# A change to a kernel

A Trainium2 kernel in Tile. Each change is traced through the code before it is run; then its result is given, and at the end why.

## The inputs

From the reference program:

~~~python
D_MODEL = 1024
BATCH = 1
SEQ = 256
DEPTH = 2
N_A_LAYERS = DEPTH // 2
N_B_LAYERS = DEPTH - N_A_LAYERS
N_DENSE_LAYERS = (DEPTH + 1) // 2
N_MOE_LAYERS = DEPTH // 2
SB_HEADS = 16
SB_HEAD_DIM = D_MODEL // SB_HEADS
DIFF_HEADS = 8
DIFF_HEAD_DIM = D_MODEL // (2 * DIFF_HEADS)
DIFF_V_DIM = 2 * DIFF_HEAD_DIM
LAMBDA_INIT_STD = 0.1
ROPE_THETA = 500000.0
ROPE_DIM = DIFF_HEAD_DIM // 4
D_FF_DENSE = 2816
N_EXPERTS = 8
TOP_K = 2
D_FF_EXPERT = 3584
BLOCK = 128
RMS_EPS = 1e-5
kernel_name = "yoco_stickbreaking_diffattn_moe_trunk"
_drawn_inputs = setup_inputs
def setup_inputs(seed: int = 0) -> dict:
    key = jax.random.key(seed)
    ks = jax.random.split(key, 24)
    f32 = jnp.float32
    D = D_MODEL
    def w(k, shape, fan_in):
        return jax.random.normal(k, shape, f32) * (fan_in ** -0.5)
    def gain(k, shape):
        return 1.0 + 0.02 * jax.random.normal(k, shape, f32)
    kv_width = 2 * DIFF_HEADS * DIFF_HEAD_DIM + DIFF_HEADS * DIFF_V_DIM
    return {
        "x": jax.random.normal(ks[0], (BATCH, SEQ, D), f32),
        "sb_norm_g": gain(ks[1], (N_A_LAYERS, D)),
        "sb_w_qkv": w(ks[2], (N_A_LAYERS, D, 3 * SB_HEADS * SB_HEAD_DIM), D),
        "sb_w_o": w(ks[3], (N_A_LAYERS, SB_HEADS * SB_HEAD_DIM, D), SB_HEADS * SB_HEAD_DIM),
        "kv_norm_g": gain(ks[4], (D,)),
        "diff_w_kv": w(ks[5], (D, kv_width), D),
        "diff_norm_g": gain(ks[6], (N_B_LAYERS, D)),
        "diff_w_q": w(ks[7], (N_B_LAYERS, D, 2 * DIFF_HEADS * DIFF_HEAD_DIM), D),
        "diff_lambda_q1": LAMBDA_INIT_STD * jax.random.normal(ks[8], (N_B_LAYERS, DIFF_HEAD_DIM), f32),
        "diff_lambda_k1": LAMBDA_INIT_STD * jax.random.normal(ks[9], (N_B_LAYERS, DIFF_HEAD_DIM), f32),
        "diff_lambda_q2": LAMBDA_INIT_STD * jax.random.normal(ks[10], (N_B_LAYERS, DIFF_HEAD_DIM), f32),
        "diff_lambda_k2": LAMBDA_INIT_STD * jax.random.normal(ks[11], (N_B_LAYERS, DIFF_HEAD_DIM), f32),
        "diff_subln_g": gain(ks[12], (N_B_LAYERS, DIFF_V_DIM)),
        "diff_w_o": w(ks[13], (N_B_LAYERS, DIFF_HEADS * DIFF_V_DIM, D), DIFF_HEADS * DIFF_V_DIM),
        "ffn_norm_g": gain(ks[14], (DEPTH, D)),
        "dense_w_gate_up": w(ks[15], (N_DENSE_LAYERS, D, 2 * D_FF_DENSE), D),
        "dense_w_down": w(ks[16], (N_DENSE_LAYERS, D_FF_DENSE, D), D_FF_DENSE),
        "moe_w_router": w(ks[17], (N_MOE_LAYERS, D, N_EXPERTS), D),
        "moe_w_gate_up": w(ks[18], (N_MOE_LAYERS, N_EXPERTS, D, 2 * D_FF_EXPERT), D),
        "moe_w_down": w(ks[19], (N_MOE_LAYERS, N_EXPERTS, D_FF_EXPERT, D), D_FF_EXPERT),
        "final_norm_g": gain(ks[20], (D,)),
    }
def setup_inputs(seed=0):
    import zlib
    import numpy as np
    out = dict(_drawn_inputs(seed))
    spreads = {}
    factors = {'diff_norm_g': 2.787,
     'diff_lambda_k1': 8.0,
     'diff_lambda_q2': 8.0,
     'final_norm_g': 8.721,
     'diff_subln_g': 3.769}
    for name, (base, spread) in spreads.items():
        noise = np.random.default_rng([zlib.crc32(name.encode()), seed]).standard_normal(out[name].shape)
        drawn = base * np.exp(spread * noise) if base else spread * noise
        out[name] = __import__('jax').numpy.asarray(drawn.astype(out[name].dtype))
    for name, factor in factors.items():
        out[name] = (out[name] * factor).astype(out[name].dtype)
    return out
~~~

## The kernel

This version passes the check below. Parts that the changes do not touch are left out, as marked.

~~~python
import math
from contextlib import ExitStack
import numpy as np
import concourse.bass as bass
import concourse.tile as tile
from concourse import mybir
from concourse._compat import with_exitstack
F32 = mybir.dt.float32
F32R = mybir.dt.float32r
I32 = mybir.dt.int32
AF = mybir.ActivationFunctionType
ALU = mybir.AluOpType
AX = mybir.AxisListType
PSUM = bass.MemoryType.PSUM
D = 1024
S = 256
# ... lines 17 to 24 left out
_WIDTHS = [("ident", 128), ("mask_a", 128), ("mask_b", 128), ("neg_tri", 128), ("neg_one", 128), ("one", 128),
# ... lines 26 to 31 left out
def make_consts():
    c = np.zeros((128, N_CONST), np.float32)
    def put(name, a):
        lo, w = _COLS[name]
        c[:, lo:lo + w] = np.broadcast_to(a, (128, w))
    i = np.arange(128)
    put("ident", np.eye(128))
# ... lines 39 to 46 left out
    ang = np.arange(S, dtype=np.float32)[:, None] * inv[None, :].astype(np.float32)
    cos, sin = np.cos(ang), np.sin(ang)
    put("cos", np.concatenate([cos, cos], 1).reshape(2, 128, 16).transpose(1, 0, 2).reshape(128, 32))
    put("sin", np.concatenate([-sin, sin], 1).reshape(2, 128, 16).transpose(1, 0, 2).reshape(128, 32))
    e = np.arange(NE)
    put("less", (e[None, :] < e[:, None]).reshape(1, 64))
    return c
class Clockwork:
# ... lines 55 to 61 stand in the diff
        ready = sorted(x[:2] + (k,) for k, x in enumerate(self.due) if x[0] <= self.now)
        for _, n, _ in ready:
            k = next(k for k, x in enumerate(self.due) if x[1] == n)
            _, _, fn, a = self.due.pop(k)
            fn(*a)
    def flush(self):
        while self.due:
            self.tick()
class Stream:
    def __init__(self, nc, raws, parts, items):
        self.nc, self.raws, self.parts, self.items = nc, raws, parts, items
        self.raw, self.split = {}, {}
        self.loaded = self.done = self.used = 0
    def start(self, n=RAW_BUFS):
        while self.loaded < min(n, len(self.items)):
            self._load()
    def _load(self):
        if self.loaded < len(self.items):
            ap = self.items[self.loaded][0]
# ... lines 81 to 84 left out
    def _split(self):
        i, half = divmod(self.done, 2)
        t, by_column = self.raw[i], self.items[i][1]
        a, b = t.shape[1], t.shape[2]
        if by_column:
            b //= 2
            src = t[:, :, half * b:(half + 1) * b]
        else:
            a //= 2
            src = t[:, half * a:(half + 1) * a]
        hi = self.parts.tile([128, a, b], F32R, name="w_hi")
        lo = self.parts.tile([128, a, b], F32R, name="w_lo")
        self.nc.scalar.copy(hi, src)
        self.nc.vector.tensor_tensor(lo, src, hi.bitcast(F32), op=ALU.subtract)
        self.split[self.done] = (hi, lo)
        self.done += 1
        if half:
            del self.raw[i]
            self._load()
    def next(self, ahead=SPLIT_BUFS - 1):
        while self.done < min(self.used + 1 + ahead, 2 * len(self.items)):
            self._split()
        self.used += 1
        return self.split.pop(self.used - 1)
@with_exitstack
def trunk(ctx: ExitStack, tc: tile.TileContext, a, cst, out, dbg=None):
# ... lines 111 to 113 left out
    consts = ctx.enter_context(tc.tile_pool(name="consts", bufs=1))
    raws = ctx.enter_context(tc.tile_pool(name="raws", bufs=RAW_BUFS))
    parts = ctx.enter_context(tc.tile_pool(name="parts", bufs=SPLIT_BUFS))
    work = Clockwork()
    def up(w, col, width=512):
        v = w[:, col:col + width].rearrange("(c p) f -> p c f", p=128)
        n = 2048 // width
        return [(v[:, k:k + n], False) for k in range(0, 8, n)]
# ... lines 122 to 124 left out
            return [(v[:, :, n * 512:(n + 1) * 512], False) for n in range(2)]
        return [(v[:, k:k + 2], by_column) for k in range(0, rows // 128, 2)]
    wqkv, wo_a = a["sb_w_qkv"][0], a["sb_w_o"][0]
    wkv, wq, wo_b = a["diff_w_kv"], a["diff_w_q"][0], a["diff_w_o"][0]
    wgu, wd = a["dense_w_gate_up"][0], a["dense_w_down"][0]
    egu, ed = a["moe_w_gate_up"][0], a["moe_w_down"][0]
    f_chunks = [(f, min(512, FF - f)) for f in range(0, FF, 512)]
    def o_loads(w):
# ... lines 133 to 141 stand in the diff
            f, n = f_chunks[k]
            items += up(wgu, f, n) + up(wgu, FF + f, n)
# ... lines 144 to 150 stand in the diff
        order = [(e, f) for e in range(NE) for f in range(0, FE, 512)]
        for k in range(len(order) + 1):
            if k < len(order):
                e, f = order[k]
                r += up(egu[e], f) + up(egu[e], FE + f)
            if k:
                e, f = order[k - 1]
                r += down(ed[e], f, 512, False)
        return r
    items += moe_items()
    h = consts.tile([128, 2, D], F32)
# ... lines 162 to 164 left out
    ident_r = consts.tile([128, 128], F32R)
    mask_ra = consts.tile([128, 256], F32R)
    mask_rb = consts.tile([128, 256], F32R)
# ... lines 168 to 174 left out
    def const(name):
        lo, w = _COLS[name]
        return C[:, lo:lo + w]
    ident = const("ident")
# ... lines 179 to 182 left out
    W = Stream(nc, raws, parts, items)
# ... lines 184 to 186 left out
    nc.scalar.dma_start(ident, cst[:, :128])
# ... lines 188 to 200 left out
    def late_consts():
        p = zt()
        nc.tensor.transpose(p[:, :64], grow, ident[:64, :64])
        nc.vector.tensor_copy(gcol[:, 8:], p[:, 8:64])
        nc.scalar.copy(ident_r, ident)
        for k in range(2):
            nc.scalar.copy(mask_ra[:, k * 128:(k + 1) * 128], const("mask_a"))
            nc.scalar.copy(mask_rb[:, k * 128:(k + 1) * 128], const("mask_b"))
    rms = ctx.enter_context(tc.tile_pool(name="rms", bufs=2))
    def rsqrt(dst, ss, n, width):
        m = rms.tile([128, 16], F32, name="ms")
        nc.vector.tensor_scalar(m[:, :n], ss, 1.0 / width, EPS, op0=ALU.mult, op1=ALU.add)
        nc.gpsimd.tensor_tensor(dst, m[:, :n], half_neg[:, :n], op=ALU.pow)
    def row_scale(r, rq=None):
# ... lines 215 to 217 left out
        finish_scale(ss, r, rq)
    def squares(ss, n):
        for t in range(2):
            sq = rms.tile([128, 512], F32, name="sq", bufs=1)
            nc.scalar.activation(sq, h[:, t, n * 512:(n + 1) * 512], AF.Square, accum_out=ss[:, n, t:t + 1])
    def finish_scale(ss, r, rq=None):
        nc.vector.tensor_tensor(ss[:, 0], ss[:, 0], ss[:, 1], op=ALU.add)
        rsqrt(r, ss[:, 0], 2, D)
        if rq is not None:
            nc.vector.tensor_scalar(rq, r, 0.125, None, op0=ALU.mult)
    def new_r():
        return rms.tile([128, 2], F32, name="r"), rms.tile([128, 2], F32, name="rq")
    mm = ctx.enter_context(tc.tile_pool(name="mm", bufs=4, space=PSUM))
    zp = ctx.enter_context(tc.tile_pool(name="z", bufs=2, space=PSUM))
# ... lines 232 to 237 stand in the diff
        nc.tensor.matmul(p, xl, wh, start=False, stop=stop)
    def split_t(ps, src, dsts, c0, scale):
        p = ps()
        pv = p.rearrange("p (c n) -> p c n", c=2)
        for c in range(2):
            for t in range(2):
                nc.tensor.transpose(pv[:, c, t * 128:(t + 1) * 128], src(t, c), ident)
        for hi, lo, g in dsts:
            if g is None:
                nc.scalar.copy(hi[:, c0:c0 + 2], pv)
                nc.vector.tensor_tensor(lo[:, c0:c0 + 2], pv, hi[:, c0:c0 + 2].bitcast(F32), op=ALU.subtract)
                continue
            for c in range(2):
                col = gcol[:, g + scale * c:g + scale * c + 1]
# ... lines 252 to 257 stand in the diff
        for s in range(nsub):
            wh, wl = W.next()
            for t in range(2):
                for k in range(a_n):
# ... lines 262 to 274 stand in the diff
            if k:
                before_last()
            for n in range(2):
                for s in range(2):
                    wh, wl = W.next()
                    for t in range(2):
                        for j in range(2):
# ... lines 282 to 288 stand in the diff
                        nc.vector.tensor_tensor(hs, ps[n, t], hs, op=ALU.add)
                    between(n)
    xtp = ctx.enter_context(tc.tile_pool(name="xt", bufs=2))
    def new_xt():
        return (xtp.tile([128, 8, S], F32R, name="x_hi"), xtp.tile([128, 8, S], F32R, name="x_lo"))
    with ExitStack() as st:
        qk = st.enter_context(tc.tile_pool(name="qk_a", bufs=2))
        sc = st.enter_context(tc.tile_pool(name="sc_a", bufs=2))
        p = zt()
        nc.tensor.transpose(p[:, :32], grow0, ident[:32, :32])
# ... lines 299 to 327 stand in the diff
                pr, r0 = i // 2, 64 * (i % 2)
                z = zs[i] = zt()
                q_, k_ = qT[r0:r0 + 64, pr], kT[r0:r0 + 64, pr]
                nc.tensor.matmul(z.rearrange("p (a b) -> p a b", b=256)[:, :, :128], k_[:, :128],
                                 q_.rearrange("p (a b) -> p a b", b=128), start=True, stop=False,
                                 skip_group_check=True)
                nc.tensor.matmul(z[:, 128:256], k_[:, 128:], q_[:, 128:], start=False, stop=False,
                                 skip_group_check=True)
                nc.tensor.matmul(z[:, :256], ident_r, mask_ra, start=False, stop=False, skip_group_check=True)
                e = sc.tile([128, 384], F32, name="e")
                nc.scalar.activation(e, z[:, :384], AF.Abs)
                nc.scalar.activation(e, e, AF.Exp, scale=-1.0)
                nc.scalar.activation(e, e, AF.Ln, bias=1.0)
                sp = sps[i] = sc.tile([128, 384], F32, name="sp")
                nc.vector.scalar_tensor_tensor(sp, z[:, :384], 0.0, e, op0=ALU.max, op1=ALU.add)
            def weights(i):
                z, sp = zs.pop(i), sps.pop(i)
# ... lines 345 to 351 stand in the diff
                if i == 0:
                    ob[0] = op.tile([128, 512], F32, name="o0")
                    ob[1] = op.tile([128, 512], F32, name="o1")
                c = slice(i * 64, (i + 1) * 64)
                nc.tensor.matmul(ob[0][:, c], w[:, :128], v[:, 0, c], start=i == 0, stop=i == 7,
                                 skip_group_check=True)
                nc.tensor.matmul(ob[1][:, c], w[:, 256:384], v[:, 0, c], start=i == 0, stop=False,
                                 skip_group_check=True)
# ... lines 360 to 391 stand in the diff
        nc.sync.dma_start(dbg["h1"].rearrange("(t p) d -> p t d", p=128), h)
# ... lines 393 to 399 stand in the diff
            n_c = f_chunks[k][1] // 128
            for n in range(2):
                ps = [mm.tile([128, 512], F32, name="mm") for _ in range(2)]
                for s in range(n_c // 2):
                    wh, wl = W.next()
                    for t in range(2):
                        for j in range(2):
# ... lines 407 to 413 stand in the diff
                after(n)
        def turn_f(sg, ht, hl, q):
            split_t(zt, lambda t, c: sg[:, t, (2 * q + c) * 128:(2 * q + c + 1) * 128],
                    [(ht, hl, None)], 2 * q, 0)
        n_f = len(f_chunks)
        xk, xq = new_xt(), None
        for k in range(n_f + 1):
            if k < n_f:
                n = f_chunks[k][1]
                nsub = 4 if n == 512 else 2
                pg = project(mm, xh, xl, n, nsub)
                sg = fb.tile([128, 2, 512], F32, name="sg")
                for t in range(2):
                    nc.scalar.activation(sg[:, t, :n], pg[t][:, :n], AF.Silu, scale=r[:, t:t + 1])
                pu = project(mm, xh, xl, n, nsub)
                for t in range(2):
                    nc.vector.scalar_tensor_tensor(sg[:, t, :n], pu[t][:, :n], r[:, t:t + 1], sg[:, t, :n],
                                                   op0=ALU.mult, op1=ALU.mult)
                ht = fb.tile([128, 4, S], F32R, name="ht_hi")
# ... lines 433 to 445 stand in the diff
    with ExitStack() as st:
# ... lines 447 to 453 stand in the diff
            nc.vector.scalar_tensor_tensor(ls, lam_in[:, 2 * k], 1.0, lam_in[:, 2 * k + 1], op0=ALU.mult,
                                           op1=ALU.mult, accum_out=lam[:, k:k + 1])
        nc.scalar.activation(lam[:, :2], lam[:, :2], AF.Exp)
        nc.vector.tensor_tensor(lam[:, 2:3], lam[:, 1:2], lam[:, 0:1], op=ALU.subtract)
        nc.vector.tensor_scalar(lam[:, 3:4], lam[:, 2:3], -LAMBDA_INIT, None, op0=ALU.add)
        neg_lam = lam[:, 3:4]
        oT = []
# ... lines 461 to 467 stand in the diff
            rot = sc.tile([128, 2, 8, 16], F32, name="rot", bufs=1)
            nc.vector.tensor_tensor(rot[:, :, :, :8], x4[:, :, :, 8:16],
                                    sin4[:, :, :, :8].to_broadcast([128, 2, 8, 8]), op=ALU.mult)
            nc.vector.tensor_tensor(rot[:, :, :, 8:], x4[:, :, :, :8],
                                    sin4[:, :, :, 8:].to_broadcast([128, 2, 8, 8]), op=ALU.mult)
# ... lines 473 to 510 stand in the diff
                for t in range(2):
                    e0, e1 = e[0][:, tiles[t]], e[1][:, tiles[t]]
                    nc.vector.tensor_scalar(e1, e1, c[:, 2 + t:3 + t], None, op0=ALU.mult)
                    nc.vector.scalar_tensor_tensor(e0, e0, c[:, t:t + 1], e1, op0=ALU.mult, op1=ALU.add)
# ... lines 515 to 524 stand in the diff
                if i == 0:
                    ob[0] = op.tile([128, 512], F32, name="o0")
                    ob[1] = op.tile([128, 512], F32, name="o1")
                c = slice(i * 128, (i + 1) * 128)
                nc.tensor.matmul(ob[0][:, c], w[:, :128], v[:, 0, c], start=i == 0, stop=i == 3,
                                 skip_group_check=True)
                nc.tensor.matmul(ob[1][:, c], w[:, 128:256], v[:, 0, c], start=i == 0, stop=False,
                                 skip_group_check=True)
# ... lines 533 to 542 stand in the diff
                                             accum_out=ss[:, 4 * t + i:4 * t + i + 1])
                rsqrt(ro, ss, 8, 128)
                nc.vector.tensor_scalar(ro, ro, 1.0 - LAMBDA_INIT, None, op0=ALU.mult)
                for t in range(2):
# ... lines 547 to 572 stand in the diff
        gn = qk.tile([128, 2, 512], F32, name="qT")
        nc.gpsimd.dma_start(gn.rearrange("p n d -> p (n d)"), a["ffn_norm_g"][1:2].to_broadcast([128, D]))
        hg = []
        ss = rms.tile([128, 2, 2], F32, name="ss")
        hgs = {}
        pls = []
# ... lines 579 to 585 stand in the diff
        def logits_half(n):
            xt = qk.tile([128, 2, 4, 128], F32, name="v")
            for t in range(2):
                p = zt().rearrange("p (c n) -> p c n", c=4)
                for c in range(4):
                    nc.tensor.transpose(p[:, c], hgs[n][:, t, c * 128:(c + 1) * 128], ident)
                if t:
                    nc.vector.tensor_copy(xt[:, t], p)
                else:
                    nc.scalar.copy(xt[:, t], p)
            for t in range(2):
                for c in range(4):
                    nc.tensor.matmul(pls[0][:, 8 * t:8 * t + 8], xt[:, t, c], wr[:, 4 * n + c],
                                     start=n == 0 and t == 0 and c == 0, stop=n == 1 and c == 3,
                                     skip_group_check=True)
        def split_half(n):
            if not hg:
                hg.extend(x.rearrange("p c k -> p (c k)").rearrange("p (t d) -> p t d", t=2) for x in new_xt())
            hg_hi, hg_lo = hg
            for t in range(2):
                cols = slice(n * 512, (n + 1) * 512)
                nc.scalar.copy(hg_hi[:, t, cols], hgs[n][:, t])
                nc.vector.tensor_tensor(hg_lo[:, t, cols], hgs[n][:, t], hg_hi[:, t, cols].bitcast(F32),
                                        op=ALU.subtract)
# ... lines 610 to 617 stand in the diff
        work.flush()
        logits_half(1)
        r, _ = new_r()
        finish_scale(ss, r)
        lg = sc.tile([128, 2, NE], F32, name="lg", bufs=1)
        for t in range(2):
            nc.vector.tensor_scalar(lg[:, t], pls[0][:, 8 * t:8 * t + 8], r[:, t:t + 1], None, op0=ALU.mult)
        li = lg[:, :, :, None].to_broadcast([128, 2, NE, NE])
        lj = lg[:, :, None, :].to_broadcast([128, 2, NE, NE])
        gtr = sc.tile([128, 2, NE, NE], F32, name="gtr", bufs=1)
        eqr = sc.tile([128, 2, NE, NE], F32, name="eqr", bufs=1)
# ... lines 629 to 633 left out
        rank = sc.tile([128, 2, NE], F32, name="rank", bufs=1)
        nc.vector.tensor_reduce(rank, gtr, axis=AX.X, op=ALU.add)
        sel = sc.tile([128, 2, NE], F32, name="sel", bufs=1)
        nc.vector.tensor_scalar(sel, rank, 2.0, None, op0=ALU.is_lt)
        pc = op.tile([128, 512], F32, name="o1")
        for t in range(2):
            o = pc[:, 8 * t:8 * t + 8]
            nc.tensor.matmul(o, const("before"), sel[:, t], start=t == 0, stop=not t, skip_group_check=True)
        nc.tensor.matmul(pc[:, 8:16], const("one"), sel[:, 0], start=False, stop=True, skip_group_check=True)
        for t in range(2):
            nc.tensor.matmul(pc[:, 16:24], const("one"), sel[:, t], start=False, stop=bool(t), skip_group_check=True)
# ... lines 645 to 648 left out
        def gates():
            most = sc.tile([128, 1], F32, name="most", bufs=1)
            nc.vector.tensor_reduce(most, pc[:, 16:24], axis=AX.X, op=ALU.max)
            nc.vector.tensor_copy(most_i, most)
            top = sc.tile([128, 2], F32, name="top", bufs=1)
            tot = sc.tile([128, 2], F32, name="tot", bufs=1)
            nc.vector.tensor_reduce(top, lg, axis=AX.X, op=ALU.max, negate=True)
            for t in range(2):
                nc.scalar.activation(lg[:, t], lg[:, t], AF.Exp, bias=top[:, t:t + 1])
            nc.scalar.preload_act_table(AF.Silu)
            nc.vector.tensor_tensor(lg, lg, sel, op=ALU.mult)
            nc.vector.tensor_reduce(tot, lg, axis=AX.X, op=ALU.add)
# ... lines 661 to 664 left out
        split_half(1)
# ... lines 666 to 669 left out
    eb = ctx.enter_context(tc.tile_pool(name="expert", bufs=2))
    x_all = [x.rearrange("p c (e n) -> p e c n", e=2) for x in new_xt()]
    def gt():
        return zt()
    def tt():
        return mm.tile([128, 512], F32, name="mm")
    gf = eb.tile([128, D], F32, name="gf", bufs=1)
    nc.gpsimd.dma_start(gf, a["final_norm_g"].rearrange("(o d) -> o d", o=1).to_broadcast([128, D]))
    def experts(slot0, W, tick_hook=None):
# ... lines 679 to 681 left out
        def choose(e):
# ... lines 683 to 685 left out
            x["hi"], x["lo"] = (v[:, e % 2] for v in x_all)
# ... lines 687 to 690 left out
        def gather(e, q):
# ... lines 692 to 694 left out
            for c in range(4):
                col = slice((4 * q + c) * 128, (4 * q + c + 1) * 128)
                for src in (hg_hi, hg_lo):
                    for t in range(2):
                        nc.tensor.matmul(p[:, c], src[:, t, col], x["s"][:, t], start=n == 0, stop=n % 4 == 3,
                                         skip_group_check=True)
                        n += 1
            hi, lo = x["hi"][:, 4 * q:4 * q + 4], x["lo"][:, 4 * q:4 * q + 4]
            nc.scalar.copy(hi, p)
            nc.vector.tensor_tensor(lo, p, hi.bitcast(F32), op=ALU.subtract)
        def slot_scales(e):
# ... lines 706 to 708 left out
            for t in range(2):
                nc.tensor.matmul(p[:, :2], s[:, t], rg[:, t, e], start=t == 0, stop=bool(t), skip_group_check=True)
            for t in range(2):
                nc.tensor.transpose(p[:, 128 * (t + 1):128 * (t + 2)], s[:, t], ident)
            nc.vector.tensor_copy(x["rg"], p[:, :2])
            nc.scalar.copy(x["st"], p[:, 128:384].rearrange("p (t n) -> p t n", t=2))
        def half_project(x):
            p = mm.tile([128, 512], F32, name="mm")
            for s in range(4):
                wh, wl = W.next()
                for k in range(2):
                    c = 2 * s + k
                    mm3(p, x["hi"][:, c], x["lo"][:, c], wh[:, k], wl[:, k], c == 0, c == 7)
                work.tick()
            return p
        def turn(k, hh):
            p = tt().rearrange("p (c n) -> p c n", c=4)
            for c in range(4):
                nc.tensor.transpose(p[:, c], hh[:, c * 128:(c + 1) * 128], ident)
            hi = eb.tile([128, 4, 128], F32R, name="he_hi")
            lo = eb.tile([128, 4, 128], F32R, name="he_lo")
            hts[k] = (hi, lo)
            nc.scalar.copy(hi, p)
            nc.vector.tensor_tensor(lo, p, hi.bitcast(F32), op=ALU.subtract)
        def expert_down(k):
# ... lines 734 to 736 left out
            hi, lo = hts.pop(k)
            for j in range(4):
                wh, wl = W.next()
                for n in range(2):
                    cols = slice(n * 512, (n + 1) * 512)
                    mm3(acc[e][n], hi[:, j], lo[:, j], wh[:, 0, cols], wl[:, 0, cols], f == 0 and j == 0,
                        f == FE - 512 and j == 3)
                work.tick()
        def give_back(e):
            x, ps = xs.pop(e), acc.pop(e)
            yh = eb.tile([128, D], F32R, name="ye_hi", bufs=1)
            yl = eb.tile([128, D], F32R, name="ye_lo", bufs=1)
            gate = x["rg"][:, 1:2]
            for n in range(2):
                cols = slice(n * 512, (n + 1) * 512)
                nc.scalar.activation(yh[:, cols], ps[n], AF.Copy, scale=gate)
                nc.vector.scalar_tensor_tensor(yl[:, cols], ps[n], gate, yh[:, cols].bitcast(F32), op0=ALU.mult,
                                               op1=ALU.subtract)
            def put(n, t):
                cols = slice(n * 512, (n + 1) * 512)
# ... lines 757 to 760 left out
            for n in range(2):
                for t in range(2):
                    work.later(2 + 2 * n + t, put, n, t)
        def prepare(e, at):
            work.later(at, choose, e)
            work.later(at + 1, gather, e, 0)
            work.later(at + 3, gather, e, 1)
            work.later(at + 5, slot_scales, e)
# ... lines 769 to 772 left out
        for k in range(len(chunks) + 1):
            if k < len(chunks):
# ... lines 775 to 779 left out
                sg = eb.tile([128, 512], F32, name="sge")
                nc.scalar.activation(sg, pg, AF.Silu, scale=x["rg"][:, 0:1])
                pu = half_project(x)
                nc.vector.scalar_tensor_tensor(sg, pu, x["rg"][:, 0:1], sg, op0=ALU.mult, op1=ALU.mult)
                work.later(3, turn, k, sg)
            else:
                work.tick()
# ... lines 787 to 790 left out
        work.flush()
# ... lines 792 to 799 left out
    r, _ = new_r()
    row_scale(r)
# ... lines 802 to 808 left out
def kernel(**inputs):
# ... lines 810 to 814 left out
    aps = {k: nc.dram_tensor(k, v.shape, mybir.dt.from_np(v.dtype), kind="ExternalInput").ap()
           for k, v in arrays.items()}
    out = nc.dram_tensor("out", (1, S, D), F32, kind="ExternalOutput").ap()
# ... lines 818 to 821 left out
~~~

## The check

Each version is built for the chip and then run in the instruction-level simulator with its race detector on. The run must end, and the outputs must be finite and agree with the reference within bounds. A version can fail by a data race, a semaphore race, a deadlock, NaN or inf, wrong values, a read of memory that it has not written, or a refusal by the build. The simulator fills memory that was never written with NaN and refuses most reads of bytes that still belong to an earlier tile. Tile gives a tile its slot at its first write; tiles of one tag take their slots in the order in which the code first writes them, while other ready work may be reordered; a deadlock over slots is found when the kernel is built.

## Change 1, to the kernel above

~~~diff
--- before.py
+++ after.py
@@ -55,7 +55,9 @@
     def __init__(self):
         self.now, self.n, self.due = 0, 0, []
     def later(self, steps, fn, *a):
-        self.due.append((self.now + steps, self.n, fn, a))
+        self.at(self.now + steps, fn, *a)
+    def at(self, step, fn, *a):
+        self.due.append((step, self.n, fn, a))
         self.n += 1
     def tick(self):
         self.now += 1
@@ -133,9 +135,8 @@
         v = w.rearrange("(c p) f -> p c f", p=128)
         return [(v[:, 4 * k:4 * k + 4, n * 512:(n + 1) * 512], False) for k in range(2) for n in range(2)]
     items = []
-    for g in range(2):
-        for part in range(3):
-            items += up(wqkv, part * D + g * 512)
+    for part, g in ((0, 0), (1, 0), (0, 1), (1, 1), (2, 0), (2, 1)):
+        items += up(wqkv, part * D + g * 512)
     items += o_loads(wo_a)
     for k in range(len(f_chunks) + 1):
         if k < len(f_chunks):
@@ -144,7 +145,9 @@
         if k:
             items += down(wd, *f_chunks[k - 1], True)
     for g in range(2):
-        items += up(wq, g * 512) + up(wkv, g * 512) + up(wkv, D + g * 512)
+        items += up(wq, g * 512) + up(wkv, g * 512)
+    for g in range(2):
+        items += up(wkv, D + g * 512)
     items += o_loads(wo_b)
     def moe_items():
         r = []
@@ -232,6 +235,8 @@
     op = ctx.enter_context(tc.tile_pool(name="o", bufs=1, space=PSUM))
     def zt():
         return zp.tile([128, 512], F32, name="z")
+    def mt():
+        return mm.tile([128, 512], F32, name="mm")
     def mm3(p, xh, xl, wh, wl, start, stop):
         nc.tensor.matmul(p, xh, wh, start=start, stop=False)
         nc.tensor.matmul(p, xh, wl, start=False, stop=False)
@@ -252,6 +257,14 @@
                 nc.scalar.activation(hi[:, c0 + c], pv[:, c], AF.Copy, scale=col)
                 nc.vector.scalar_tensor_tensor(lo[:, c0 + c], pv[:, c], col, hi[:, c0 + c].bitcast(F32),
                                                op0=ALU.mult, op1=ALU.subtract)
+    def to_t(nat, dst, t):
+        p = mt().rearrange("p (c n) -> p c n", c=4)
+        for c in range(4):
+            nc.tensor.transpose(p[:, c], nat[:, t, c * 128:(c + 1) * 128], ident)
+        if t:
+            nc.vector.tensor_copy(dst[:, :, t * 128:(t + 1) * 128], p)
+        else:
+            nc.scalar.copy(dst[:, :, t * 128:(t + 1) * 128], p)
     def project(mm, xh, xl, width=512, nsub=4):
         ps = [mm.tile([128, 512], F32, name="mm") for _ in range(2)]
         a_n = 8 // nsub
@@ -262,13 +275,18 @@
                     c = a_n * s + k
                     mm3(ps[t][:, :width], xh[:, c, t * 128:(t + 1) * 128], xl[:, c, t * 128:(t + 1) * 128],
                         wh[:, k], wl[:, k], c == 0, c == 7)
-            work.tick()
+                work.tick()
         return ps
     def transpose_h(ps, dsts, half):
         for q in range(2):
-            c0 = 4 * half + 2 * q
-            split_t(ps, lambda t, c: h[:, t, (c0 + c) * 128:(c0 + c + 1) * 128],
-                    [(hi, lo, g + c0) for hi, lo, g in dsts], c0, 1)
+            transpose_q(ps, dsts, 2 * half + q)
+    def transpose_q(ps, dsts, q):
+        c0 = 2 * q
+        split_t(ps, lambda t, c: h[:, t, (c0 + c) * 128:(c0 + c + 1) * 128],
+                [(hi, lo, g + c0) for hi, lo, g in dsts], c0, 1)
+    def transpose_later(dsts, half):
+        for q in range(2):
+            work.later(2 + q, transpose_q, zt, dsts, 2 * half + q)
     def out_project(mm, oh, ol, before_last, between):
         ps = {(n, t): mm.tile([128, 512], F32, name="mm") for n in range(2) for t in range(2)}
         for k in range(2):
@@ -282,7 +300,7 @@
                             c = 4 * k + 2 * s + j
                             mm3(ps[n, t], oh[:, c, t * 128:(t + 1) * 128], ol[:, c, t * 128:(t + 1) * 128],
                                 wh[:, j], wl[:, j], c == 0, c == 7)
-                    work.tick()
+                        work.tick()
                 if k:
                     for t in range(2):
                         hs = h[:, t, n * 512:(n + 1) * 512]
@@ -299,29 +317,22 @@
         nc.vector.tensor_copy(gcol[:, :8], p[:, :8])
         xh, xl = new_xt()
         transpose_h(zt, [(xh, xl, 0)], 0)
-        work.later(1, transpose_h, zt, [(xh, xl, 0)], 1)
+        for q in range(2):
+            work.later(1 + q, transpose_q, zt, [(xh, xl, 0)], 2 + q)
         r, rq = new_r()
-        work.later(2, row_scale, r, rq)
-        work.later(3, late_consts)
+        work.later(4, row_scale, r, rq)
+        work.later(6, late_consts)
         oh, ol = new_xt()
         def to_heads(ps, scale, eng, dst):
-            nat = qk.tile([128, 2, 512], F32, name="nat")
+            nat = qk.tile([128, 2, 512], F32, name="nat", bufs=1)
             for t in range(2):
                 if eng == "act":
                     nc.scalar.activation(nat[:, t], ps[t], AF.Copy, scale=scale[:, t:t + 1])
                 else:
                     nc.vector.tensor_scalar(nat[:, t], ps[t], scale[:, t:t + 1], None, op0=ALU.mult)
-            def turn():
-                for t in range(2):
-                    p = zt().rearrange("p (c n) -> p c n", c=4)
-                    for c in range(4):
-                        nc.tensor.transpose(p[:, c], nat[:, t, c * 128:(c + 1) * 128], ident)
-                    if t:
-                        nc.vector.tensor_copy(dst[:, :, t * 128:(t + 1) * 128], p)
-                    else:
-                        nc.scalar.copy(dst[:, :, t * 128:(t + 1) * 128], p)
-            work.later(1, turn)
-        def sb_heads(g, qT, kT, v, per_tick, gap):
+            for t in range(2):
+                work.later(2 + t, to_t, nat, dst, t)
+        def sb_heads(g, qT, kT, v, first, pace, from_values):
             ws, zs, sps = {}, {}, {}
             ob = {}
             def scores(i):
@@ -345,7 +356,7 @@
                 nc.tensor.matmul(z[:, :384], const("neg_tri"), sp, start=False, stop=False, skip_group_check=True)
                 nc.tensor.matmul(z[:, 256:384], const("neg_one"), sp[:, 128:256], start=False, stop=True,
                                  skip_group_check=True)
-                w = ws[i] = qk.tile([128, 384], F32, name="w", bufs=6)
+                w = ws[i] = qk.tile([128, 384], F32, name="w", bufs=11)
                 nc.scalar.activation(w, z[:, :384], AF.Exp)
             def values(i):
                 w = ws.pop(i)
@@ -360,32 +371,34 @@
                 nc.tensor.matmul(ob[1][:, c], w[:, 128:256], v[:, 1, c], start=False, stop=i == 7,
                                  skip_group_check=True)
             def finish():
-                nat = qk.tile([128, 2, 512], F32, name="nat")
+                nat = qk.tile([128, 2, 512], F32, name="nat", bufs=1)
                 nc.scalar.copy(nat[:, 0], ob[0])
                 nc.vector.tensor_copy(nat[:, 1], ob[1])
-                def turn():
-                    for q in range(2):
-                        split_t(zt, lambda t, c: nat[:, t, (2 * q + c) * 128:(2 * q + c + 1) * 128],
-                                [(oh, ol, None)], 4 * g + 2 * q, 0)
-                work.later(1, turn)
+                def turn(q):
+                    split_t(zt if g else mt, lambda t, c: nat[:, t, (2 * q + c) * 128:(2 * q + c + 1) * 128],
+                            [(oh, ol, None)], 4 * g + 2 * q, 0)
+                for q in range(2):
+                    work.later(1 + q, turn, q)
             for i in range(8):
-                k = i // per_tick
-                work.later(k, scores, i)
-                work.later(k + 1, weights, i)
-                work.later(k + 1 + gap, values, i)
-            work.later(7 // per_tick + 1 + gap, finish)
+                k = int(pace * i)
+                work.at(first + k, scores, i)
+                work.at(first + k + 2, weights, i)
+                work.at(max(first + k + 5, from_values + i), values, i)
+            work.at(max(first + k + 5, from_values + i) + 1, finish)
+        base = work.now
+        vs = [qk.tile([128, 2, 512], F32, name="v") for _ in range(2)]
         for g in range(2):
             qT = qk.tile([128, 4, S], F32, name="qT")
             kT = qk.tile([128, 4, S], F32, name="kT")
-            v = qk.tile([128, 2, 512], F32, name="v")
             to_heads(project(mm, xh, xl), rq, "act", qT)
             to_heads(project(mm, xh, xl), r, "dve", kT)
-            work.later(2, sb_heads, g, qT, kT, v, 1 + g, 3 if g == 0 else 2)
+            sb_heads(g, qT, kT, vs[g], base + 20 + 16 * g, 2 - 0.25 * g, base + 42 + 8 * g)
+        for v in vs:
             ps = project(mm, xh, xl)
             nc.scalar.activation(v[:, 0], ps[0], AF.Copy, scale=r[:, 0:1])
             nc.vector.tensor_scalar(v[:, 1], ps[1], r[:, 1:2], None, op0=ALU.mult)
         x2 = new_xt()
-        out_project(mm, oh, ol, work.flush, lambda n: work.later(1, transpose_h, zt, [x2 + (8,)], n))
+        out_project(mm, oh, ol, work.flush, lambda n: transpose_later([x2 + (8,)], n))
         xh, xl = x2
         nc.scalar.preload_act_table(AF.Silu)
     if "h1" in dbg:
@@ -393,7 +406,7 @@
     with ExitStack() as st:
         fb = st.enter_context(tc.tile_pool(name="f_sb", bufs=2))
         r, _ = new_r()
-        work.later(2, row_scale, r)
+        work.later(5, row_scale, r)
         hts = {}
         def dense_down(k, after):
             ht, hl = hts.pop(k)
@@ -407,7 +420,7 @@
                             c = 2 * s + j
                             mm3(ps[t], ht[:, c, t * 128:(t + 1) * 128], hl[:, c, t * 128:(t + 1) * 128],
                                 wh[:, j], wl[:, j], c == 0, c == n_c - 1)
-                    work.tick()
+                        work.tick()
                 for t in range(2):
                     hs = h[:, t, n * 512:(n + 1) * 512]
                     nc.vector.tensor_tensor(hs, ps[t], hs, op=ALU.add)
@@ -433,13 +446,13 @@
                 hl = fb.tile([128, 4, S], F32R, name="ht_lo")
                 hts[k] = (ht, hl)
                 for q in range(n // 256):
-                    work.later(1 + q, turn_f, sg, ht, hl, q)
+                    work.later(2 + q, turn_f, sg, ht, hl, q)
             else:
                 xq = new_xt()
                 nc.scalar.preload_act_table(AF.Exp)
             if k:
                 last = k == n_f
-                dense_down(k - 1, (lambda n: work.later(1, transpose_h, zt, [xk + (16,), xq + (24,)], n)) if last
+                dense_down(k - 1, (lambda n: transpose_later([xq + (24,), xk + (16,)], n)) if last
                            else (lambda n: None))
     if "h2" in dbg:
         nc.sync.dma_start(dbg["h2"].rearrange("(t p) d -> p t d", p=128), h)
@@ -447,7 +460,7 @@
         qk = st.enter_context(tc.tile_pool(name="qk_b", bufs=2))
         sc = st.enter_context(tc.tile_pool(name="sc_b", bufs=2))
         r, rq = new_r()
-        work.later(2, row_scale, r, rq)
+        work.later(5, row_scale, r, rq)
         lam = sc.tile([128, 4], F32, name="lam", bufs=1)
         ls = sc.tile([128, 64], F32, name="ls", bufs=1)
         for k in range(2):
@@ -461,7 +474,7 @@
         cos4 = const("cos").rearrange("p (t o n) -> p t o n", t=2, o=1)
         sin4 = const("sin").rearrange("p (t o n) -> p t o n", t=2, o=1)
         def to_rotary(ps, scale, dst):
-            nat = qk.tile([128, 2, 512], F32, name="nat")
+            nat = qk.tile([128, 2, 512], F32, name="nat", bufs=1)
             nc.scalar.activation(nat[:, 0], ps[0], AF.Copy, scale=scale[:, 0:1])
             nc.vector.tensor_scalar(nat[:, 1], ps[1], scale[:, 1:2], None, op0=ALU.mult)
             x4 = nat.rearrange("p t (n d) -> p t n d", d=64)
@@ -473,38 +486,30 @@
             nc.vector.tensor_tensor(x4[:, :, :, :16], x4[:, :, :, :16],
                                     cos4.to_broadcast([128, 2, 8, 16]), op=ALU.mult)
             nc.vector.tensor_tensor(x4[:, :, :, :16], x4[:, :, :, :16], rot, op=ALU.add)
-            def turn():
+            for t in range(2):
+                work.later(3 + t, to_t, nat, dst, t)
+        tiles = (slice(0, 128), slice(128, 384))
+        def diff_heads(g, qT, kT, v, first, pace, from_values):
+            es, ws, ob, wts = {}, {}, {}, {}
+            def scores(i, j):
+                if j == 0:
+                    es[i] = ([sc.tile([128, 384], F32, name=f"e{k}", bufs=4 - 2 * k) for k in range(2)],
+                             sc.tile([128, 4], F32, name="m"), sc.tile([128, 4], F32, name="s"))
+                e, m, s = es[i]
+                z = zt()
+                q_, k_ = qT[64 * j:64 * j + 64, i], kT[64 * j:64 * j + 64, i]
+                nc.tensor.matmul(z[:, :128], q_[:, :128], k_[:, :128], start=True, stop=False, skip_group_check=True)
+                nc.tensor.matmul(z[:, 128:384], q_[:, 128:], k_, start=False, stop=False, skip_group_check=True)
+                nc.tensor.matmul(z.rearrange("p (a b) -> p a b", b=256)[:, :, :128], ident_r,
+                                 mask_rb.rearrange("p (a b) -> p a b", a=2), start=False, stop=True,
+                                 skip_group_check=True)
                 for t in range(2):
-                    p = zt().rearrange("p (c n) -> p c n", c=4)
-                    for c in range(4):
-                        nc.tensor.transpose(p[:, c], nat[:, t, c * 128:(c + 1) * 128], ident)
-                    if t:
-                        nc.vector.tensor_copy(dst[:, :, t * 128:(t + 1) * 128], p)
-                    else:
-                        nc.scalar.copy(dst[:, :, t * 128:(t + 1) * 128], p)
-            work.later(2, turn)
-        tiles = (slice(0, 128), slice(128, 384))
-        def diff_heads(g, qT, kT, v, per_tick, gap):
-            ps_, ws, ob, wts = {}, {}, {}, {}
-            def scores(i):
-                e = [sc.tile([128, 384], F32, name=f"e{j}", bufs=4 - 2 * j) for j in range(2)]
-                m = sc.tile([128, 4], F32, name="m")
-                s = sc.tile([128, 4], F32, name="s")
-                for j in range(2):
-                    z = zt()
-                    q_, k_ = qT[64 * j:64 * j + 64, i], kT[64 * j:64 * j + 64, i]
-                    nc.tensor.matmul(z[:, :128], q_[:, :128], k_[:, :128], start=True, stop=False,
-                                     skip_group_check=True)
-                    nc.tensor.matmul(z[:, 128:384], q_[:, 128:], k_, start=False, stop=False, skip_group_check=True)
-                    nc.tensor.matmul(z.rearrange("p (a b) -> p a b", b=256)[:, :, :128], ident_r,
-                                     mask_rb.rearrange("p (a b) -> p a b", a=2), start=False, stop=True,
-                                     skip_group_check=True)
-                    for t in range(2):
-                        nc.vector.tensor_reduce(m[:, 2 * j + t:2 * j + t + 1], z[:, tiles[t]], axis=AX.X,
-                                                op=ALU.max, negate=True)
-                        nc.scalar.activation(e[j][:, tiles[t]], z[:, tiles[t]], AF.Exp,
-                                             bias=m[:, 2 * j + t:2 * j + t + 1],
-                                             accum_out=s[:, 2 * j + t:2 * j + t + 1])
+                    nc.vector.tensor_reduce(m[:, 2 * j + t:2 * j + t + 1], z[:, tiles[t]], axis=AX.X,
+                                            op=ALU.max, negate=True)
+                    nc.scalar.activation(e[j][:, tiles[t]], z[:, tiles[t]], AF.Exp,
+                                         bias=m[:, 2 * j + t:2 * j + t + 1], accum_out=s[:, 2 * j + t:2 * j + t + 1])
+            def weights(i):
+                e, _, s = es.pop(i)
                 c = sc.tile([128, 4], F32, name="c")
                 nc.vector.reciprocal(c, s)
                 nc.vector.tensor_scalar(c[:, 2:], c[:, 2:], neg_lam, None, op0=ALU.mult)
@@ -515,10 +520,10 @@
                 ws[i] = e[0]
             def turn(i):
                 w = ws.pop(i)
-                z = zt()
+                z = zt() if g else mt()
                 for c in range(3):
                     nc.tensor.transpose(z[:, c * 128:(c + 1) * 128], w[:, c * 128:(c + 1) * 128], ident)
-                wt = wts[i] = qk.tile([128, 384], F32, name="wt", bufs=4)
+                wt = wts[i] = qk.tile([128, 384], F32, name="wt", bufs=7)
                 nc.scalar.copy(wt, z[:, :384])
             def values(i):
                 w = wts.pop(i)
@@ -533,10 +538,10 @@
                 nc.tensor.matmul(ob[1][:, c], w[:, 256:384], v[:, 1, c], start=False, stop=i == 3,
                                  skip_group_check=True)
             def finish():
-                nat = qk.tile([128, 2, 512], F32, name="nat")
+                nat = qk.tile([128, 2, 512], F32, name="nat", bufs=1)
                 ss = sc.tile([128, 8], F32, name="oss")
                 ro = sc.tile([128, 8], F32, name="ro")
-                sq = sc.tile([128, 128], F32, name="osq")
+                sq = sc.tile([128, 128], F32, name="osq", bufs=1)
                 for t in range(2):
                     for i in range(4):
                         nc.scalar.activation(sq, ob[t][:, i * 128:(i + 1) * 128], AF.Square,
@@ -547,26 +552,30 @@
                     nc.vector.tensor_tensor(nat[:, t].rearrange("p (i d) -> p i d", d=128),
                                             ob[t].rearrange("p (i d) -> p i d", d=128),
                                             ro[:, 4 * t:4 * t + 4, None].to_broadcast([128, 4, 128]), op=ALU.mult)
-                def turn_o():
-                    for q in range(2):
-                        split_t(zt, lambda t, c: nat[:, t, (2 * q + c) * 128:(2 * q + c + 1) * 128],
-                                [(oT[0], oT[1], 32)], 4 * g + 2 * q, 0)
-                work.later(1, turn_o)
+                def turn_o(q):
+                    split_t(zt if g else mt, lambda t, c: nat[:, t, (2 * q + c) * 128:(2 * q + c + 1) * 128],
+                            [(oT[0], oT[1], 32)], 4 * g + 2 * q, 0)
+                for q in range(2):
+                    work.later(2 + q, turn_o, q)
             for i in range(4):
-                k = i // per_tick
-                work.later(k, scores, i)
-                work.later(k + 2, turn, i)
-                work.later(k + 2 + gap, values, i)
-            work.later(3 // per_tick + 2 + gap, finish)
+                k = int(pace * i)
+                for j in range(2):
+                    work.at(first + k + j, scores, i, j)
+                work.at(first + k + 2, weights, i)
+                work.at(first + k + 5, turn, i)
+                work.at(max(first + k + 7, from_values + i), values, i)
+            work.at(max(first + k + 7, from_values + i) + 1, finish)
+        base = work.now
+        vs = [qk.tile([128, 2, 512], F32, name="v") for _ in range(2)]
         for g in range(2):
             qT = qk.tile([128, 4, S], F32, name="qT")
             kT = qk.tile([128, 4, S], F32, name="kT")
-            v = qk.tile([128, 2, 512], F32, name="v")
             to_rotary(project(mm, *xq), rq, qT)
             if g:
                 oT.extend(new_xt())
             to_rotary(project(mm, *xk), r, kT)
-            work.later(3, diff_heads, g, qT, kT, v, 1 + g, 2 - g)
+            diff_heads(g, qT, kT, vs[g], base + 21 + 16 * g, 4 - g, base + 42 + 7 * g)
+        for v in vs:
             ps = project(mm, *xk)
             nc.scalar.activation(v[:, 0], ps[0], AF.Copy, scale=r[:, 0:1])
             nc.vector.tensor_scalar(v[:, 1], ps[1], r[:, 1:2], None, op0=ALU.mult)
@@ -579,7 +588,7 @@
         def norm_half(n):
             if not pls:
                 pls.append(op.tile([128, 512], F32, name="o0"))
-            hgs[n] = qk.tile([128, 2, 512], F32, name="nat")
+            hgs[n] = qk.tile([128, 2, 512], F32, name="kT")
             for t in range(2):
                 nc.vector.tensor_tensor(hgs[n][:, t], h[:, t, n * 512:(n + 1) * 512], gn[:, n], op=ALU.mult)
             squares(ss, n)
@@ -610,8 +619,8 @@
         def after_o(n):
             if n == 0:
                 work.later(1, norm_half, 0)
-                work.later(2, logits_half, 0)
-                work.later(2, split_half, 0)
+                work.later(3, logits_half, 0)
+                work.later(3, split_half, 0)
             else:
                 norm_half(1)
         out_project(mm, *oT, work.flush, after_o)
~~~

### Trace

1. Hunks, in order.
- `Clockwork.at`: absolute steps. `later` becomes a call to it.
- `items`: qkv load order becomes q0, k0, q1, k1, v0, v1. The `wq`/`wkv` loads change likewise.
- `mt()`: takes PSUM tag `mm` (4 slots). `to_t` transposes one `t` through it.
- `project`, `out_project`, `dense_down`: `work.tick()` moves inside `for t`, doubling the ticks.
- `transpose_q`/`transpose_later`: half transposes become quarter transposes.
- Stage A: `nat` bufs=1, `w` bufs=11, two `v` tiles, absolute steps in `sb_heads`, `turn(q)` split in two.
- Dense stage: `row_scale`, `turn_f` and the last transposes get new delays.
- Stage B: same reshaping in `diff_heads`, with `wt` bufs=7 and `osq` bufs=1.
- `norm_half`: tag `nat` becomes `kT`. The delays of `logits_half`/`split_half` go from 2 to 3.

2. Does the stream order match the consumers? Stage A calls `project` for q0, k0 (g=0), q1, k1 (g=1), then v0, v1. The items list is `((0, 0), (1, 0), (0, 1), (1, 1), (2, 0), (2, 1))` in (part, g): identical. In stage B, `up(wq) + up(wkv)` per g and then the two `D + g * 512` loads match q, k, q, k, v, v. Both agree.

3. Tick counts. `project` with `nsub=4` now ticks 4 × 2 = 8 times. With b = `base` taken before the loop, q0 covers ticks b+1..8, k0 9..16, q1 17..24, k1 25..32, v0 33..40, v1 41..48. Neither `Stream.next` nor `_split` ticks. `out_project` therefore starts at now = b+48.

4. Early stage A. `transpose_q` for quarters 2 and 3 runs at ticks 1 and 2 and writes columns 4..7 of `xh`. `project` reads c = 4 at s=2, after four ticks, so the write comes first. `row_scale` at 4 precedes the first use of `rq` at 8, and `late_consts` at 6 precedes the use of `ident_r` at 20.

5. `nat`, one slot. q0's `nat` is written at 8 and read by `to_t` at 10 and 11. k0's is written at 16 and read at 18 and 19, q1's at 24 (26, 27), k1's at 32 (34, 35). Each new tile follows the last read of the old one in code order, so the single slot turns over.

6. Scores. For g=0, `first` = 20 and pace 2 put scores at 20, 22, ..., 34, after qT and kT are finished at 19. For g=1, `first` = 36, after 35; int(1.75 i) = 0, 1, 3, 5, 7, 8, 10, 12 gives 36..48. Weights follow two steps later. Are more than two `z` tiles live? At step 22 `weights(0)` has a lower `n` than `scores(1)`, so it runs first. At 36 `weights(7)` of g=0 was queued earlier than g=1's `scores(0)`. At 39 `weights(1)` precedes `scores(2)`. At most two are live.

7. `w`, eleven slots. Eight tiles of g=0 are written by step 36. g=1 writes at 38, 39 and 41, making eleven. `values(0)` of g=0 at 42 consumes one before the next write at 43. The count fits exactly.

8. Values of g=0. `work.at(max(first + k + 5, from_values + i), values, i)`: with first 20 and from_values 42, i=0 gives max(25, 42) = 42, i=3 gives max(31, 45) = 45, i=7 gives max(39, 49) = 49. `v[0]` is written after tick 40, so the reads from 42 see it. `finish` is at max(39, 49) + 1 = 50. `values(0)` of g=1 is also at 50, but with a larger `n`, so `o0`/`o1` are drained before being taken again.

9. Who writes `oh` before `out_project` reads it? `finish` at 50 queues `work.later(1 + q, turn, q)`, so `turn(0)` runs at 51 and `turn(1)` at 52. They call `split_t(..., [(oh, ol, None)], 4 * g + 2 * q, 0)`, writing columns 0, 1 and then 2, 3.

After the two v projections come `x2 = new_xt()` and `out_project(mm, oh, ol, work.flush, ...)`, at now = 48. No flush stands between them. Inside, `work.flush` is `before_last`, called only under `if k:`. For k=0, n=0, s=0, t=0, the index `c = 4 * k + 2 * s + j` is 0 and 1, and `mm3(ps[n, t], oh[:, c, ...], ol[:, c, ...], ...)` reads both before the tick to 49.

10. Could an earlier write have filled those bytes? `oh, ol = new_xt()` only names tiles, and the only printed writer of this pair is `split_t` through `turn`. By tick 48 only `values(0..6)` of g=0 have run, and head 7 is not yet accumulated. Before 51 there are three visits: t=0 of s=0 at now 48, t=1 of s=0 at 49, t=0 of s=1 (c = 2, 3) at 50. All read columns with no earlier write.

Could scheduling put `turn` ahead? Dependencies follow code order: a read traced before the write cannot be made to depend on it, and the later write must come after the read. The old timing checks the arithmetic: four ticks per project, k0 ending at 8, `sb_heads` at 10, `finish` at 10 + 7 + 4 = 21, `turn` at 22, `out_project` at 24. The old write preceded the read; the new one is three ticks late. This read is of never-written memory.

11. Would `mt()` deadlock inside `out_project`? `ps[0, 0]` and `ps[0, 1]` are written first, then the two turns at 51 and 52 take two slots, then `ps[1, *]` wait for those to be released by the copies in `split_t`. No cycle.

12. Stage B by the same count. g=0: first 21, pace 4, values at max(28+4i, 42+i) = 42..45, `finish` 46, `turn_o` at 48 and 49. `out_project` starts at 48 with columns 0, 1 written; columns 2, 3 are read at 50, after 49. This stage is in order. `wt` writes for g=0 fall at 26, 30, 34, 38 and for g=1 at 42, 45, 48, 51, within seven slots.

13. Remaining places. `transpose_later` writes columns 4, 5 at tick 2 and 6, 7 at tick 3 of the next stage; its project reads them after four and six ticks. `norm_half(0)` at +1 precedes `logits_half` at +3 within n=1's four ticks. `hgs` under `kT` has the same 1024 fp32 per partition. Space grows by 5 × 1536 bytes for `w` less 4096 for `nat` in stage A, which is small.

14. Weighing. One fault, certain on every schedule: stage A's first output-projection matmuls read `oh`/`ol` columns 0..3 before `turn` at 51 and 52. Being the tiles' first access, it should surface as a read of memory never written. NaN in the result, or a builder complaint about a tile without a slot, are the lesser possibilities.

Verdict before the run: it reads memory that it has not written, or goes out of bounds (chance of passing: 4 in 100).

### Result

The version read memory that it had not written, or went out of bounds.

~~~text
RuntimeError: Attempt to read data for sbuf tensor x_hi_162 (id: 33) accessed memory that's uninitialized
~~~

## Trying a fix

Steps 9 and 10 found it: `x_hi_162` is likely `oh`, whose columns 0 to 3 `out_project` reads from 48 while `turn` writes at 51 and 52. A repair must finish all eight g=0 heads by 46; `v[0]` already exists after 40.

~~~diff
--- before.py
+++ after.py
@@ -384,6 +384,6 @@
                 work.at(first + k, scores, i)
                 work.at(first + k + 2, weights, i)
-                work.at(max(first + k + 5, from_values + i), values, i)
-            work.at(max(first + k + 5, from_values + i) + 1, finish)
+                work.at(max(first + k + 5, from_values + i // 2), values, i)
+            work.at(max(first + k + 5, from_values + i // 2) + 1, finish)
         base = work.now
         vs = [qk.tile([128, 2, 512], F32, name="v") for _ in range(2)]
~~~

Two heads per step put g=0 values at 42 to 45, `finish` at 46 and the turns at 47 and 48, before the reads at 48 and 50. For g=1 the values run at 50 to 53 and `finish` at 54, after `o0` and `o1` are drained. The `w` tiles are released earlier, and `mt()` finds slots beside v1's two tiles. A second fault hidden in stage B or the router remains the main risk. Chance of passing: 88 in 100.

The patched version passed the check.

The run confirms that eight heads finished by 46 give `oh` its columns before they are read; the patched version was not run on a chip. This cures the fault and keeps the finer ticks and absolute steps. It gives up g=0's one head per step, and g=1's too, which the fault did not need. "must finish all eight g=0 heads by 46" holds only with `out_project`'s start and the printed delays unchanged. Stage B needed no mending.

## Why change 1 failed

The rule comes from the code and the check: `out_project` reads whatever the bytes of `oh`/`ol` hold, and the simulator refuses these matmul reads of bytes never written. `work.flush` comes only under `if k:`, so it cannot help the k=0 reads. Before the change the relative delays protected them: the g=0 turn ran two ticks before `out_project` began.

On a chip the same program would multiply leftover SBUF bytes into `h`. The dependency only holds the later write back, so the harm follows from the code (not run).

The trace in hindsight. Steps 9 and 10 decided it. The message settles the doubt left in step 14 between this refusal, NaN and a builder complaint about a slot. The failing run did not test step 12's finding that stage B is in order; the patched version left stage B as it was and passed, which agrees with that step. Nothing in the argument rested on left-out lines, beyond counting printed writers only.

To carry over. When work is moved to absolute steps of a tick clock, compute, for each part of a tile that is read, the step of its producer, including the follow-up `later` calls, and compare it with the tick at which the first read of that part is traced, noting where a flush actually stands. Another part may be written after the consumer has begun, as stage B's columns 2 and 3 are: they are written at 49, one tick after `out_project` starts and before their read at 50.
